# A change to a kernel

A Trainium2 kernel in raw Bass. Each change is traced through the code before it is run; then its result is given, and at the end why.

## The inputs

From the reference program:

~~~python
D_MODEL = 1024
BATCH = 1
SEQ = 256
DEPTH = 2
CTX_LEN = 256
GRID_W = 64
Q_BLOCK = 128
ROPE_THETA = 10000.0
EPS = 1e-6
MLA_HEADS = 6
MLA_Q_RANK = 256
MLA_KV_RANK = 128
MLA_NOPE = 64
MLA_ROPE = 32
MLA_V = 64
MLA_WIDTH = MLA_HEADS * MLA_V
GQA_HEADS = 6
GQA_KV_HEADS = 2
GQA_HEAD_DIM = 64
GQA_WIDTH = GQA_HEADS * GQA_HEAD_DIM
CONV_CH = 256
CONV_K = 31
MIX_WIDTH = MLA_WIDTH + GQA_WIDTH + CONV_CH
L_MLA_KV = 0
L_MLA_KR = L_MLA_KV + MLA_KV_RANK
L_GQA_K = L_MLA_KR + MLA_ROPE
L_GQA_V = L_GQA_K + GQA_KV_HEADS * GQA_HEAD_DIM
KV_COLS = L_GQA_V + GQA_KV_HEADS * GQA_HEAD_DIM
OFF_MLA_Q = 0
OFF_KV = OFF_MLA_Q + MLA_Q_RANK
OFF_GQA_Q = OFF_KV + KV_COLS
OFF_CONV = OFF_GQA_Q + GQA_WIDTH
OFF_GATE = OFF_CONV + 2 * CONV_CH
IN_COLS = OFF_GATE + MIX_WIDTH
N_MIXERS = 3
DA_HEADS = 8
DA_HEAD_DIM = 64
DA_V_DIM = 2 * DA_HEAD_DIM
ROPE_F = DA_HEAD_DIM // 4
FN_GROUPS = 8
FN_GROUP_DIM = D_MODEL // FN_GROUPS
HY_ORDER = 2
HY_EMB = 33
HY_BANDS = (HY_EMB - 1) // 2
def setup_inputs(seed=0):
    out = dict(first_inputs(seed))
    for name, value in second_inputs(seed + 1).items():
        if name != "x":
            out[name + "_2"] = value
    return out
def setup_inputs(seed=0):
    import zlib
    import numpy as np
    out = dict(_drawn_inputs(seed))
    spreads = {}
    factors = {'ctx': 3.001,
     'norm_w': 5.288,
     'b_mod': 4.539,
     'mla_q_norm': 7.526,
     'mla_kv_norm': 8.0,
     'gqa_q_norm': 8.0,
     'gqa_k_norm': 8.0,
     'conv_dw_b': 8.0,
     'conv_ln_w': 8.0,
     'conv_ln_b': 8.0,
     'conv_pw_b': 8.0,
     'norm1_g_2': 8.0,
     'norm2_g_2': 3.69,
     'attn_lq1_2': 5.543,
     'attn_lk1_2': 8.0,
     'attn_subln_g_2': 8.0,
     'fnet_b_o_2': 7.095,
     'final_g_2': 2.839}
    for name, (base, spread) in spreads.items():
        noise = np.random.default_rng([zlib.crc32(name.encode()), seed]).standard_normal(out[name].shape)
        drawn = base * np.exp(spread * noise) if base else spread * noise
        out[name] = __import__('jax').numpy.asarray(drawn.astype(out[name].dtype))
    for name, factor in factors.items():
        out[name] = (out[name] * factor).astype(out[name].dtype)
    return out
~~~

## The kernel

This version passes the check below. Parts that the changes do not touch are left out, as marked.

~~~python
from contextlib import ExitStack
import math
import numpy as np
import concourse.bass as bass
from concourse import mybir
F32 = mybir.dt.float32
F32R = mybir.dt.float32r
I32 = mybir.dt.int32
U32 = mybir.dt.uint32
ALU = mybir.AluOpType
ACT = mybir.ActivationFunctionType
AX_X = mybir.AxisListType.X
P = 128
D = 1024
KT = D // P
LAT = 256
TOK = 512
EPS = 1e-6
# ... lines 19 to 25 left out
ROW = LAT + 2 * PAD
# ... lines 27 to 30 left out
FF_TILES = D_FF // P
EXPERTS = 8
SLOTS = 128
OVER = 3
FAR = 4096.0
LAM_INIT = 0.8 - 0.6 * math.exp(0.0)
SLOT = 4096
RING = 4
FRONT_RING = 3
MOE_RING = 7
HALF = SLOT // 2
HI_RING = 3
FF_CHUNKS = D_FF // 512
R_NORM, R_N1, R_N2, R_FB, R_FINAL, R_FINAL2, R_C, R_BMOD, R_ADA, R_ALL = 0, 2, 4, 6, 7, 8, 9, 13, 19, 31
S_MQ, S_MKV, S_GQ, S_GK, S_DWB, S_LNW, S_LNB, S_PWB, S_SUB, S_ALL = 0, 4, 6, 8, 10, 14, 18, 22, 26, 27
T_ID, T_SEL, T_PART, T_RED, T_EPS, T_ROW, T_FRONT = 0, 128, 136, 137, 142, 143, 160
T_ONES, T_ROT, T_ROT32 = 160, 288, 416
T_COS, T_SIN, T_COS32, T_SIN32 = 448, 704, 960, 1216
T_DFT, T_DFTC, T_DFTS, T_IOTA, T_UPPER, T_ALL = 1472, 1728, 2240, 2752, 3008, 3136
# ... lines 50 to 99 left out
    def next(self):
        b, n = self.g % 8, self.g // 8
        self.g += 1
        return b, n
    def skip(self, n):
        self.g += n
# ... lines 106 to 135 left out
def build(nc, a, table, out, dumps=None):
    chunks = weight_chunks(a)
    index = {}
    for i, (name, _) in enumerate(chunks):
# ... lines 140 to 144 left out
    landed_at, earlier, total, loads = [], [], [0] * RING, [0] * RING
    for i, (_, parts) in enumerate(chunks):
# ... lines 147 to 151 left out
    with ExitStack() as ctx:
        def sb(name, shape, dt=F32):
            return ctx.enter_context(nc.sbuf_tensor(name, shape, dt))
        def sem(name):
            return ctx.enter_context(nc.semaphore(name))
        S_SCRATCH = 21400
        with ExitStack() as under:
            ring, H, modrow, scratch = [under.enter_context(nc.sbuf_tensor(name, shape, F32)) for name, shape in (
                ("ring", [P, RING * SLOT]), ("H", [P, KT, TOK]), ("modrow", [P, 2, 512]), ("scratch", [P, S_SCRATCH]))]
            X = under.enter_context(nc.sbuf_tensor("X", [P, KT, TOK], F32))
        ring_r, H_r, modrow_r, scratch_r = [sb(name, shape, F32R) for name, shape in (
            ("ring_r", [P, RING * SLOT]), ("H_r", [P, KT * TOK]), ("modrow_r", [P, KT, P]), ("scratch_r", [P, S_SCRATCH]))]
        X_r = sb("X_r", [P, KT, TOK], F32R)
        tab = sb("tab", [P, T_ALL])
        vec = sb("vec", [P, KT, 32])
        svec = sb("svec", [P, 32])
        taps = sb("taps", [P, 2, 2 * CONV_K])
        mod = [sb(f"mod{m}", [P, (24, 24, 48, 48)[m], 2]) for m in range(4)]
        cond = sb("cond", [P, 2, KT, 34])
        root = sb("root", [P, 4, 48])
# ... lines 172 to 179 left out
        nmax = sb("nmax", [P, 2, 2])
        rsum = sb("rsum", [P, 2, 2])
        rinv = sb("rinv", [P, 4, 2])
        def view(off, *shape, memory=scratch):
            n = int(np.prod(shape))
            assert off + n <= S_SCRATCH, (off, shape)
            v = memory[:, off:off + n]
            if len(shape) == 2:
                return v.rearrange("p (a b) -> p a b", a=shape[0])
            if len(shape) == 3:
                return v.rearrange("p (a b c) -> p a b c", a=shape[0], b=shape[1])
            return v
# ... lines 192 to 207 left out
        UP_FLAT = view(14848, 4 * ROW)
# ... lines 209 to 239 left out
        M0 = (MOE_RING - RING) * SLOT
        H2T = view(M0, 2, D)
# ... lines 242 to 257 stand in the diff
        MX = view(R0 + 16, 2, 8)
        IXF = view(R0 + 48, 2, 8)
        OH1 = view(R0 + 64, 2, 8)
        OH2 = view(R0 + 80, 2, 8)
        MASK = view(R0 + 96, 2, 8)
        GW = view(R0 + 112, 2, 8)
        DIF = view(R0 + 128, 2)
        EXD = view(R0 + 130, 2)
        G1 = view(R0 + 132, 2)
        G2 = view(R0 + 134, 2)
        POSM = view(R0 + 136, 2, 8)
        NMSK = view(R0 + 152, 2, 8)
        OVR = view(R0 + 168, 1)
# ... lines 271 to 276 stand in the diff
        ident = tab[:, T_ID:T_ID + P]
        ones = tab[:, T_ONES:T_ONES + P]
        rot = tab[:, T_ROT:T_ROT + P]
        rot32 = tab[64:96, T_ROT32:T_ROT32 + 32]
        cos, sin = tab[:, T_COS:T_COS + LAT], tab[:, T_SIN:T_SIN + LAT]
        cos32, sin32 = tab[64:96, T_COS32:T_COS32 + LAT], tab[64:96, T_SIN32:T_SIN32 + LAT]
        bank_ready = [sem(f"bank_ready{b}") for b in range(8)]
        bank_taken = [sem(f"bank_taken{b}") for b in range(8)]
        pass_ready = [sem(f"pass_ready{b}") for b in range(8)]
        pass_taken = [sem(f"pass_taken{b}") for b in range(8)]
# ... lines 287 to 300 left out
        squares_ready = sem("squares_ready")
        sums_ready = sem("sums_ready")
        seed_ready = sem("seed_ready")
# ... lines 304 to 326 left out
        list_ready = sem("list_ready")
        pick_ready = sem("pick_ready")
# ... lines 329 to 335 stand in the diff
        tokens_landed = sem("tokens_landed")
        slot_rows_ready = sem("slot_rows_ready")
        row_turn = sem("row_turn")
# ... lines 339 to 346 stand in the diff
            return TOK if l == 0 else LAT
        def streams(n):
# ... lines 349 to 372 left out
        def unit1(l, u):
            per = 4 if l == 0 else 2
# ... lines 375 to 380 left out
        def squares(i):
            if i == 5:
                return H[:, :, LAT:TOK]
            return view(6144 if i in (1, 2) else 10752 if i < 5 else 12288 if i < 7 else 2048, KT, TOK)
# ... lines 385 to 439 left out
        def raw1(n, memory):
            name, l, c0, c1 = HALVES1[n]
            s0, width = slots[index[name][l]] * SLOT, WIDTH1.get(name, 512)
            w = memory[:, s0:s0 + KT * width].rearrange("p (k n) -> p k n", k=KT)
            return w[:, 4 * c1:4 * c1 + 4, :] if c0 is None else w[:, :, c0:c1]
        def high1(n):
            name, l, c0, c1 = HALVES1[n]
            rows, width = (4, 512) if c0 is None else (KT, c1 - c0)
            o = FRONT_RING * SLOT + n % 2 * HALF
# ... lines 449 to 455 stand in the diff
            s, off = moe_slots[h // 2 % MOE_RING], h % 2 * HALF
            memory, s = (in_ring, s) if s < RING else (in_scratch, s - RING)
            return memory[:, s * SLOT + off:s * SLOT + off + HALF]
# ... lines 459 to 485 left out
        OUT = view(0, 2, D)
# ... lines 487 to 511 left out
        def _(sp):
            sp.dma_start(xin[:, 0:2, :], a["x"][0].rearrange("(t p) d -> p t d", p=P)).then_inc(x_landed, 16)
            sp.dma_start(xin[:, 2:4, :], a["ctx"][0].rearrange("(t p) d -> p t d", p=P)).then_inc(x_landed, 16)
            for i, (_, parts) in enumerate(chunks):
# ... lines 516 to 520 left out
                if i == len(FIRST) * 2 + 1:
                    sp.dma_start(tab[:, T_FRONT:T_ALL], table[:, T_FRONT:T_ALL]).then_inc(table_rest_landed, 16)
# ... lines 523 to 548 left out
        def _(pool):
            for dst, src in small_loads[1::2]:
                pool.dma_start(dst, src).then_inc(vectors2_landed, 16)
# ... lines 552 to 558 stand in the diff
                pool.dma_start(token_rows[1 + P * tt:1 + P * tt + P, :], H2T[:, tt, :]).then_inc(rows_stored, 16)
            pool.wait_ge(rows_stored, 32)
            pool.wait_ge(list_ready, 1)
            passes = pool.value_load(LIST[0:1, 12:13], min_val=EXPERTS, max_val=EXPERTS + OVER)
            with pool.Fori(0, passes) as j:
                pool.wait_ge(slot_rows_ready, j + 1)
                pool.sem_inc(row_turn, 1)
# ... lines 566 to 571 stand in the diff
            taken_chunks = [0]
            release = []
            counts = {"h": 0, "h hi": 0, "sums": 0, "roots": 0, "mixed": 0, "half": 0}
            def product(out_, w, x_, first, last):
                m = nc.tensor.matmul(out_, w, x_, start=first, stop=last)
                if release and not last:
                    m.then_inc(release.pop(0), 1)
                return m
# ... lines 580 to 582 left out
            def start():
                b, n = t.next()
                if n:
                    pe.wait_ge(bank_taken[b], n)
                return b, n
            def group(parts, out_of, paced=None):
# ... lines 589 to 593 left out
                m.then_inc(bank_ready[b], 1)
# ... lines 595 to 601 left out
            def transposes(parts):
                b, _ = start()
                for dst, src, n in parts(bank[b]):
                    m = nc.tensor.transpose(dst, src, ident[0:n, 0:n])
                m.then_inc(bank_ready[b], 1)
            row_turn = {}
# ... lines 608 to 987 left out
            for n, (name, half) in enumerate(FF_HALVES):
                pe.wait_ge(lo_ready, SPLIT1 + n + 1)
                hi, lo = ff_high(n), ff_half(n, ring_r)
                if name.startswith("w2"):
# ... lines 992 to 995 left out
                    for k in range(FF_TILES // 2):
                        kk = FF_TILES // 2 * half + k
# ... lines 998 to 1017 left out
            for g in range(KT):
# ... lines 1019 to 1024 left out
                last.then_inc(bank_ready[b], 1)
# ... lines 1026 to 1041 left out
            for k in range(KT):
# ... lines 1043 to 1045 left out
                if k == KT - 1:
                    last.then_inc(bank_ready[rb], 1)
            pe.wait_ge(bank_taken[rb], rn + 1)
            for tt in range(2):
                group([(HIDDEN[:, P * tt:P * tt + P], tab[:, T_SEL:T_SEL + EXPERTS])], lambda bk: bk[:, 0:EXPERTS])
            for i in range(4):
# ... lines 1052 to 1057 stand in the diff
            group([(ones, MASK[:, 0, :]), (upper, MASK[:, 1, :])], lambda bk: bk[:, 0:EXPERTS])
            group([(MASK[:, tt, :], tab[:, T_ONES:T_ONES + 1]) for tt in range(2)], lambda bk: bk[0:EXPERTS, 0:1])
            counted = t.g - 1
            def gather_half(half):
# ... lines 1062 to 1066 left out
                last.then_inc(pass_ready[5 + half], 1)
# ... lines 1068 to 1071 left out
            for b in (5, 6):
                pe.sem_inc(pass_taken[b], 1)
            for _ in range(HI_RING):
                pe.sem_inc(hi_used, 1)
            pe.wait_ge(pick_ready, 1)
            gather_half(0)
            for _ in range(RANK_SKIP):
                b, _ = start()
                pe.sem_inc(bank_ready[b], 1)
                pe.sem_inc(bank_taken[b], 1)
# ... lines 1082 to 1087 left out
            nc.tensor.matmul(bank[b][0:1, 0:OVER], tab[0:EXPERTS, T_PART:T_PART + 1], SELR[0:EXPERTS, :],
                             start=True, stop=True)
            nc.tensor.matmul(bank[b][0:1, 3:4], tab[0:EXPERTS, T_ONES:T_ONES + 1], OVR[0:EXPERTS, :],
# ... lines 1091 to 1097 stand in the diff
            def turn_gathered(j):
                pe.wait_ge(tokens_landed, j * 16 + 16)
                for half in range(2):
                    pe.wait_ge(pass_taken[5 + half], j + 2)
                    for k in range(4):
# ... lines 1103 to 1108 stand in the diff
                    h, _, kind, i, _ = next(halves)
                    assert (kind, i) == (kind_, i_)
# ... lines 1111 to 1113 left out
                    for bank_ in ((3, 4) if by_bank else (None,)):
# ... lines 1115 to 1119 left out
                        for n_, (b, x_, (row, c0), _) in enumerate(these):
                            ends = last and b not in [q[0] for q in these[n_ + 1:]]
                            m = product(bank[b][:, :], x_[0], lo[:, row, c0:c0 + 512], False, ends)
                            if ends:
                                m.then_inc(pass_ready[b], 1)
                    if kind == "w2" and not last:
                        m.then_inc(hi_used, 1)
                    else:
                        release.append(hi_used)
                def up(b, kind, i):
                    for half in range(2):
                        ks = range(4 * half, 4 * half + 4)
                        half_products(kind, i, [(b, (HE[:, kk, :], HE_LO[:, kk, :]), (kk % 4, 0), kk == 0)
# ... lines 1133 to 1151 stand in the diff
                    if i < FF_CHUNKS:
                        pe.wait_ge(pass_taken[0], j * 7 + (i + 1))
                        up(0, "w1", i)
# ... lines 1155 to 1161 stand in the diff
                        pe.wait_ge(pass_taken[7], j + 2)
                        for tt in range(2):
                            last = nc.tensor.matmul(bank[7][:, 0:1], PICK[:, 0, tt, :], tab[:, T_ROW + tt:T_ROW + tt + 1],
# ... lines 1165 to 1174 stand in the diff
                                turn_gathered(j)
                            half_products("w2", i - 1, [
                                (3 + half, [x_[:, (i - 1) % 2, 2 * wh + q, :] for x_ in (HT, HT_LO)],
                                 (q, 512 * half), i == 1 and wh == 0 and q == 0)
# ... lines 1179 to 1208 stand in the diff
            t = Turns()
            chained = [0]
            counts = {"scaled": 0}
            def link(ins):
                chained[0] += 1
                ins.then_inc(act_chain, 1)
                act.wait_ge(act_chain, chained[0])
            act.dma_start(tab[:, 0:T_FRONT], table[:, 0:T_FRONT]).then_inc(table_landed, 16)
            for dst, src in small_loads[::2]:
                act.dma_start(dst, src).then_inc(vectors_landed, 16)
            def take(func, dst, src, b, n, **kw):
                act.wait_ge(bank_ready[b], n + 1)
                nc.scalar.activation(dst, src, func, **kw).then_inc(bank_taken[b], 1)
            def mix_high(k, t0, t1, b, n):
                act.wait_ge(bank_taken[b], n + 1)
                nc.scalar.activation(H_HI[:, k, t0:t1], GATE[:, k, t0:t1], ACT.Copy).then_inc(mix_hi, 1)
            def copy_and_square(dst, dsq, src, b, n):
                act.wait_ge(bank_ready[b], n + 1)
                nc.scalar.activation(dst, src, ACT.Copy)
                nc.scalar.activation(dsq, src, ACT.Square).then_inc(bank_taken[b], 1)
# ... lines 1229 to 1232 left out
            def seed(columns):
                b, n = t.next()
                act.wait_ge(bank_ready[b], n + 1)
                nc.scalar.activation(root[:, 1, 0:columns], bank[b][:, 0:columns], ACT.Abs_reciprocal_sqrt,
                                     bias=tab[:, T_EPS:T_EPS + 1]).then_inc(seed_ready, 1)
            def square(i, k, written):
                n_tok = norm_params(i)[0]
                if written:
                    act.wait_ge(bank_taken[written[k][0]], written[k][1] + 1)
                nc.scalar.activation(squares(i)[:, k, 0:n_tok], X[:, k, 0:n_tok], ACT.Square).then_inc(squares_ready, 1)
# ... lines 1243 to 1247 left out
            def norm(i, written, ahead=lambda k: None, after_seed=lambda: None, between=lambda: None):
# ... lines 1249 to 1260 left out
                if i in (1, 3):
                    for s, t0, t1 in streams(n_tok):
                        for k in range(KT):
# ... lines 1264 to 1268 left out
                            nc.scalar.activation((HHI if i == 1 else HHI2)[:, k, t0:t1], H[:, k, t0:t1], ACT.Identity,
                                                 bias=mod[m][:, shift * KT + k, s:s + 1]).then_inc(h_hi_ready, 1)
# ... lines 1271 to 1339 left out
                def gates(half):
                    for j in (2 * half, 2 * half + 1):
                        b, n = t.next()
                        take(ACT.Silu, GATE[:, j, 0:nq], bank[b][:, 0:nq], b, n)
# ... lines 1344 to 1462 left out
            for what, u in attention_steps(2 * DA_HEADS, FILL[2]):
# ... lines 1464 to 1467 left out
                elif what == "exps":
                    for i, (b, n) in enumerate(score_turns[u]):
                        act.wait_ge(max_ready, 72 + 2 * u + i + 1)
                        nc.scalar.activation(PR2[:, u % 2, i, :], bank[b][:, :], ACT.Exp,
                                             bias=nmax[:, u % 2, i:i + 1], accum_out=rsum[:, u % 2, i:i + 1])\
# ... lines 1473 to 1476 left out
                elif what == "values":
# ... lines 1478 to 1483 left out
                    if u in (HEADS_AHEAD, 2 * DA_HEADS - 1):
                        act.wait_ge(bank_taken[b], n + 1)
                        units = slice(0, HEADS_AHEAD) if u == HEADS_AHEAD else slice(HEADS_AHEAD, 2 * DA_HEADS)
                        nc.scalar.activation(ssq[:, 1, units], ssq[:, 0, units], ACT.Abs_reciprocal_sqrt, scale=1.0 / P,
                                             bias=tab[:, T_EPS:T_EPS + 1]).then_inc(heads_seed, 1)
            for g in range(4):
                b, n = t.next()
                take(ACT.Identity, H[:, 2 * g:2 * g + 2, 0:LAT], bank[b][:, :].rearrange("p (h q) -> p h q", h=2), b, n,
                     scale=subg[:, 0:1])
# ... lines 1493 to 1497 left out
            for n, (name, half) in enumerate(FF_HALVES):
# ... lines 1499 to 1511 left out
                elif name.startswith("w3"):
                    used = [t.next(), t.next()]
                    for j, (b, bn) in enumerate(used):
                        act.wait_ge(bank_ready[b], bn + 1)
                        nc.scalar.activation(HID[:, n - 1 + j, :], bank[b][:, 0:LAT], ACT.Copy).then_inc(part_ready, 1)
# ... lines 1517 to 1530 left out
            for g in range(KT):
                b, n = t.next()
                if g % 2 == 0:
                    take(ACT.Copy, H[:, g, 0:LAT], bank[b][:, 0:LAT], b, n)
            norm(6, x_tiles())
            b, n = t.next()
            take(ACT.Copy, HIDDEN[:, 0:LAT], bank[b][:, 0:LAT], b, n)
            t.skip(2)
# ... lines 1539 to 1544 stand in the diff
            def split_high(j, i):
                if i % 2 == 0:
# ... lines 1547 to 1549 left out
                nc.scalar.activation(HI_PARTS[i % HI_RING], raw_half(i), ACT.Copy).then_inc(hi_ready, 1)
            split_high(0, 0)
            def tokens_high(turn):
                for half in range(2):
                    act.wait_ge(pass_ready[5 + half], turn)
                    nc.scalar.activation(HE[:, 4 * half:4 * half + 4, :],
# ... lines 1556 to 1561 stand in the diff
                for what, i in moe_events():
                    if what == "split":
                        split_high(j, i)
                    elif what == "tokens":
# ... lines 1566 to 1600 stand in the diff
            t = Turns()
            v = nc.vector
            chained = [0]
            counts = {"roots": 0, "rope": 0, "h hi": 0, "mixed": 0}
            mod_last = {}
            def link(ins):
                chained[0] += 1
                ins.then_inc(dve_chain, 1)
                dve.wait_ge(dve_chain, chained[0])
            def ready():
                b, n = t.next()
                dve.wait_ge(bank_ready[b], n + 1)
                return b, n
            def written(b, n):
                dve.wait_ge(bank_taken[b], n + 1)
# ... lines 1616 to 1623 left out
            def mod_add(m, part, turn):
                b, n = turn
                dve.wait_ge(bank_ready[b], n + 1)
# ... lines 1627 to 1633 left out
            def roots(columns):
                y, p_, r = (root[:, i, 0:columns] for i in range(1, 4))
# ... lines 1636 to 1642 left out
            def add_squares(i, k):
# ... lines 1644 to 1647 left out
                total = v.tensor_tensor(squares(i)[:, k, 0:n_tok], squares(i)[:, k, 0:n_tok],
# ... lines 1649 to 1653 left out
            def norm(i, x_written):
                n_tok, m, scale, shift, r = norm_params(i)
# ... lines 1656 to 2037 left out
            for s in range(RING, MOE_RING):
                dve.sem_inc(weights_used[s], 1)
# ... lines 2040 to 2051 left out
            for g in range(KT):
                if g % 2:
                    b, n = ready()
                    v.tensor_copy(H[:, g, 0:LAT], bank[b][:, 0:LAT]).then_inc(bank_taken[b], 1)
                else:
                    t.skip(1)
            x = residual(3, 2, LAT, None, 6)
            norm(6, x)
            iota = tab[:, T_IOTA:T_IOTA + 256]
            t.skip(1)
# ... lines 2062 to 2068 stand in the diff
            v.tensor_tensor(DIF, MX[:, :, 1], MX[:, :, 0], ALU.subtract).then_inc(diff_ready, 1)
            v.max_index(IXU[:, 0, :], MX[:, 0, :], LG[:, 0, :])
            link(v.max_index(IXU[:, 1, :], MX[:, 1, :], LG[:, 1, :]))
            link(v.tensor_copy(IXF, IXU[:, :, :]))
            for tt in range(2):
                v.tensor_scalar(OH1[:, tt, :], iota[:, 0:EXPERTS], IXF[:, tt, 0:1], None, ALU.is_equal)
                last = v.tensor_scalar(OH2[:, tt, :], iota[:, 0:EXPERTS], IXF[:, tt, 1:2], None, ALU.is_equal)
            link(last)
            v.tensor_tensor(MASK, OH1, OH2, ALU.add).then_inc(mask_ready, 1)
# ... lines 2078 to 2094 left out
            for tt in range(2):
                last = v.tensor_scalar(GW[:, tt, :], OH1[:, tt, :], G1[:, tt:tt + 1], None, ALU.mult)
            link(last)
            for tt in range(2):
                last = v.scalar_tensor_tensor(GW[:, tt, :], OH2[:, tt, :], G2[:, tt:tt + 1], GW[:, tt, :],
                                              ALU.mult, ALU.add)
            link(last)
# ... lines 2102 to 2107 stand in the diff
            written(b, n)
            v.tensor_scalar(SELR[0:EXPERTS, :], iota[0:EXPERTS, 0:OVER], RNK[0:EXPERTS, :], OVR[0:EXPERTS, :],
                            ALU.is_equal, ALU.mult).then_inc(sel_ready, 1)
            link(v.memset(LISTF[0:1, :], 0.0))
            v.tensor_copy(LISTF[0:1, 0:EXPERTS], iota[0:1, 0:EXPERTS])
            v.memset(LISTF[0:1, 16 + EXPERTS:16 + EXPERTS + OVER], float(SLOTS))
            def tokens_low(turn, halves=(0, 1)):
                for half in halves:
                    dve.wait_ge(tokens_hi_ready, turn * 2 + (half - 1))
                    ks = slice(4 * half, 4 * half + 4)
                    v.tensor_tensor(HE_LO[:, ks, :], bank[5 + half][:, :].rearrange("p (k s) -> p k s", k=4),
                                    HE[:, ks, :].bitcast(F32), ALU.subtract).then_inc(pass_taken[5 + half], 1)
# ... lines 2120 to 2127 left out
            def split_low(j, i):
                dve.wait_ge(hi_ready, j * HALVES + (SPLIT_BEFORE + i + 1))
                v.tensor_tensor(low_half(i), raw_half(i), HI_PARTS[i % HI_RING].bitcast(F32),
                                ALU.subtract).then_inc(lo_ready, 1)
            split_low(0, 0)
            dve.wait_ge(list_ready, 1)
            passes = dve.value_load(LIST[0:1, 12:13], min_val=EXPERTS, max_val=EXPERTS + OVER)
            def pick(e, off):
# ... lines 2136 to 2143 stand in the diff
                    if what == "split":
                        split_low(j, i)
                    elif what == "tokens":
# ... lines 2147 to 2162 stand in the diff
                        dve.wait_ge(hidden_hi_ready, j * 7 + (FF_TILES + i + 1))
                        v.tensor_tensor(HT_LO[:, i % 2, :, :],
# ... lines 2165 to 2207 stand in the diff
        'mla_w_ukv', 'gqa_q_norm', 'gqa_k_norm', 'conv_dw_w', 'conv_dw_b', 'conv_ln_w', 'conv_ln_b', 'conv_pw_w',
# ... lines 2209 to 2227 left out
~~~

## The check

Each version is built for the chip and then run in the instruction-level simulator with its race detector on. The run must end, and the outputs must be finite and agree with the reference within bounds. A version can fail by a data race, a semaphore race, a deadlock, NaN or inf, wrong values, a read of memory that it has not written, or a refusal by the build. The simulator fills memory that was never written with NaN and refuses most reads of bytes that still belong to an earlier tile. The race detector takes semaphore waits and drains, with what follows from them, as order. Queue order serves between TensorE's matmuls and transposes, except in the row-tile case below; on another engine it does not order a compute instruction's write after an earlier compute instruction's read, whatever the distance. It also counts as data races, when nothing orders them, two engines on one PSUM bank and 32-partition quadrant, reads included; two matmuls from different row tiles of one tiling mode into one bank and quadrant; and two Pool instructions in which different Q7 cores both read or both write the same 16 partitions, the cores being counted from each operand's start partition. A wait on an engine's compute instruction covers its earlier compute instructions. Most reads of SBUF or PSUM bytes last written under another tensor's name are refused, padding included.

## Change 1, to the kernel above

~~~diff
--- before.py
+++ after.py
@@ -242,16 +242,20 @@
         HE = view(M0 + 2048, KT, SLOTS, memory=scratch_r)
         HE_LO = modrow_r[:, :, :]
         PICK = view(M0 + 3072, 2, 2, P)
-        PLACE = view(M0 + 3584, LAT, memory=scratch_r)
-        slot_gate = sb("slot_gate", [P, 1])
+        slot_gate = sb("slot_gate", [P, 2])
         slot_row = sb("slot_row", [P, 1], I32)
+        result_row = sb("result_row", [P, 1], I32)
+        RESULT = H2T[:, 1, :]
+        result_rows = nc.dram_tensor("result_rows", (1 + 2 * LAT, D), F32).ap()
+        X_ROWS = X[:, :, LAT:TOK]
+        GATE_WIDE, FINAL_WIDE = X[:, 0:4, 0:LAT], X[:, 4:8, 0:LAT]
+        CHOSEN = view(4096, 2, 2, D)
         GATHERED = H2T[:, 0, :]
         token_rows = nc.dram_tensor("token_rows", (1 + LAT, D), F32).ap()
         SIL = cond[:, :, :, :].rearrange("p a b c -> p (a b c)")[:, 0:512]
         HIDDEN = view(M0 + 3840, 512)
         HT = view(M0 + 4352, 2, 4, SLOTS, memory=scratch_r)
         HT_LO = view(M0 + 5376, 2, 4, SLOTS, memory=scratch_r)
-        Y_HI, Y_LO = X_r[:, 0:4, LAT:TOK], X_r[:, 4:8, LAT:TOK]
         HI_PARTS = [H_r[:, 0:HALF], H_r[:, HALF:2 * HALF], view(M0 + 6400, HALF, memory=scratch_r)]
         R0 = M0 + 6400 + HALF
         LG = view(R0, 2, 8)
@@ -271,6 +275,8 @@
         RNK = view(R0 + 169, 1)
         SELR = view(R0 + 170, 3)
         LISTF = view(R0 + 173, 32)
+        RESULT_ROWS = view(R0 + 205, 2, 8)
+        RESULT_COL = view(R0 + 221, 2)
         IXU = sb("IXU", [P, 2, 8], U32)
         LIST = sb("LIST", [1, 32], I32)
         bank = [ctx.enter_context(nc.psum_tensor(f"bank{b}", [P, 512], F32)) for b in range(8)]
@@ -329,7 +335,6 @@
         hi_ready = sem("hi_ready")
         lo_ready = sem("lo_ready")
         hi_used = sem("hi_used")
-        y_hi_ready = sem("y_hi_ready")
         zeros_set = sem("zeros_set")
         zero_row_stored = sem("zero_row_stored")
         rows_stored = sem("rows_stored")
@@ -339,8 +344,14 @@
         tokens_hi_ready = sem("tokens_hi_ready")
         hidden_hi_ready = sem("hidden_hi_ready")
         moe_added = sem("moe_added")
-        final_scaled = sem("final_scaled")
+        result_stored = sem("result_stored")
+        wide_ready = sem("wide_ready")
+        wide_taken = sem("wide_taken")
+        chosen_landed = [sem(f"chosen_landed{tt}") for tt in range(2)]
+        sum_ready = sem("sum_ready")
         final_root = sem("final_root")
+        final_ready = sem("final_ready")
+        final_rest_ready = sem("final_rest_ready")
         stored = sem("stored")
         block = ctx.enter_context(nc.Block())
         def queries(l):
@@ -449,7 +460,6 @@
             return ring_r[:, o:o + rows * width].rearrange("p (k n) -> p k n", k=rows)
         SPLIT_BEFORE = SPLIT1 + len(FF_HALVES)
         RANK_SKIP = 0
-        COMBINED = ((2, 8, 8), (1, 8, 8), (3, 2, 2), (4, 2, 2))
         HALVES = 2 * len(moe_order())
         assert HALVES % HI_RING == 0 and len(moe_order()) % MOE_RING == 0
         def half_slot(h, in_ring, in_scratch):
@@ -552,7 +562,9 @@
             nc.gpsimd.memset(UP_FLAT, 0.0).then_inc(zeros_set, 1)
             pool.wait_ge(zeros_set, 1)
             pool.dma_start(token_rows[0:1, :], UP_FLAT[0:1, 0:D]).then_inc(zero_row_stored, 16)
+            pool.dma_start(result_rows[0:1, :], UP_FLAT[0:1, 0:D]).then_inc(result_stored, 16)
             pool.wait_ge(zero_row_stored, 16)
+            pool.wait_ge(result_stored, 16)
             nc.gpsimd.memset(UP_FLAT, 0.0).then_inc(pads_clear, 1)
             pool.wait_ge(pass_taken[7], 1)
             for tt in range(2):
@@ -566,6 +578,17 @@
                 pool.indirect_dma_start(GATHERED, None, token_rows[:, :],
                                         bass.IndirectOffsetOnAxis(ap=slot_row[:, 0:1], axis=0))\
                     .then_inc(tokens_landed, 16)
+                pool.wait_ge(pass_taken[4], j + 2)
+                pool.sem_inc(row_turn, 1)
+                pool.indirect_dma_start(result_rows[:, :],
+                                        bass.IndirectOffsetOnAxis(ap=result_row[:, 0:1], axis=0), RESULT, None)\
+                    .then_inc(result_stored, 16)
+            pool.wait_ge(result_stored, passes * 16 + 16)
+            pool.sem_inc(row_turn, 1)
+            for tt in range(2):
+                for choice in range(2):
+                    r = 1 + LAT * choice + P * tt
+                    pool.dma_start(CHOSEN[:, tt, choice, :], result_rows[r:r + P, :]).then_inc(chosen_landed[tt], 16)
         @block.tensor
         def _(pe):
             t = Turns()
@@ -1052,6 +1075,10 @@
                 tt, half = i // 2, i % 2
                 transposes(lambda bk: [(bk[:, P * k:P * k + P], H[:, 4 * half + k, P * tt:P * tt + P], P)
                                        for k in range(4)])
+            for i in range(4):
+                tt, half = i // 2, i % 2
+                transposes(lambda bk: [(bk[:, P * k:P * k + P], X[:, 4 * half + k, P * tt:P * tt + P], P)
+                                       for k in range(4)])
             pe.wait_ge(mask_ready, 1)
             upper = tab[:, T_UPPER:T_UPPER + P]
             group([(upper, MASK[:, 0, :])], lambda bk: bk[:, 0:EXPERTS])
@@ -1091,7 +1118,19 @@
                              start=True, stop=True).then_inc(bank_ready[b], 1)
             for g in range(t.g - 8, t.g):
                 pe.wait_ge(bank_taken[g % 8], g // 8 + 1)
-            for b in (0, 1, 2, 3, 4, 7):
+            for b in (2, 3, 4, 7):
+                pe.sem_inc(pass_taken[b], 1)
+            for i in range(4):
+                if i >= 2:
+                    pe.wait_ge(wide_taken, i - 1)
+                for k in range(4):
+                    kk = 4 * (i % 2) + k
+                    column = mod[3][:, 5 * KT + kk, 0:1] if i < 2 else vec[:, kk, R_FINAL2:R_FINAL2 + 1]
+                    last = nc.tensor.matmul(bank[i % 2][:, P * k:P * k + P], column.broadcast_to([P, P]), ident,
+                                            start=True, stop=True)
+                last.then_inc(wide_ready, 1)
+            pe.wait_ge(wide_taken, 4)
+            for b in (0, 1):
                 pe.sem_inc(pass_taken[b], 1)
             pe.wait_ge(list_ready, 1)
             passes = pe.value_load(LIST[0:1, 12:13], min_val=EXPERTS, max_val=EXPERTS + OVER)
@@ -1103,6 +1142,16 @@
                         f = P * (4 * half + k)
                         last = nc.tensor.transpose(bank[5 + half][:, P * k:P * k + P], GATHERED[:, f:f + P], ident)
                     last.then_inc(pass_ready[5 + half], 1)
+            def gates():
+                for c, of in enumerate(((1, lambda tt: tab[:, T_ONES:T_ONES + 1]),
+                                        (0, lambda tt: RESULT_COL[:, tt:tt + 1]))):
+                    for tt in range(2):
+                        last = nc.tensor.matmul(bank[7][:, c:c + 1], PICK[:, of[0], tt, :], of[1](tt),
+                                                start=tt == 0, stop=tt == 1)
+                        if release:
+                            last.then_inc(release.pop(0), 1)
+                last.then_inc(pass_ready[7], 1)
+            gates()
             with pe.Fori(0, passes) as j:
                 halves = iter(half_chunks())
                 def half_products(kind_, i_, parts, last, by_bank=False):
@@ -1133,19 +1182,12 @@
                                                 for kk in ks], half == 1)
                     release.append(weights_used[moe_slots[at[kind, i] % MOE_RING]])
                 def turn_hidden(i):
-                    pe.wait_ge(pass_taken[1], j * 8 + (i + 1))
-                    pe.wait_ge(pass_taken[2], j * 8 + i)
+                    pe.wait_ge(pass_taken[1], j * 7 + (i + 1))
+                    pe.wait_ge(pass_taken[2], j * 7 + i)
                     for q in range(4):
                         last = nc.tensor.transpose(bank[2][:, P * q:P * q + P], HIDDEN[:, P * q:P * q + P], ident)
                     last.then_inc(pass_ready[2], 1)
                 at = {c: n_ for n_, c in enumerate(moe_order())}
-                pe.wait_ge(pass_taken[7], j + 1)
-                for tt in range(2):
-                    nc.tensor.transpose(bank[7][:, P * tt:P * tt + P], PICK[:, 0, tt, :], ident)
-                for tt in range(2):
-                    last = nc.tensor.matmul(bank[7][:, LAT:LAT + 1], PICK[:, 1, tt, :], tab[:, T_ONES:T_ONES + 1],
-                                            start=tt == 0, stop=tt == 1)
-                last.then_inc(pass_ready[7], 1)
                 pe.wait_ge(pass_taken[5], j + 2)
                 pe.wait_ge(pass_taken[6], j + 2)
                 for i in range(FF_CHUNKS + 1):
@@ -1155,7 +1197,7 @@
                     if 0 < i < FF_CHUNKS:
                         turn_hidden(i)
                     if i < FF_CHUNKS:
-                        pe.wait_ge(pass_taken[1], j * 8 + (i + 1))
+                        pe.wait_ge(pass_taken[1], j * 7 + (i + 1))
                         up(1, "w3", i)
                     if i == 0:
                         pe.wait_ge(pick_ready, j + 2)
@@ -1165,10 +1207,10 @@
                                                     start=tt == 0, stop=tt == 1)
                         last.then_inc(pass_ready[7], 1)
                     if i:
-                        pe.wait_ge(pass_taken[2], j * 8 + (i + 1))
+                        pe.wait_ge(pass_taken[2], j * 7 + (i + 1))
                         if i == 1:
-                            pe.wait_ge(pass_taken[3], j * 2 + 1)
-                            pe.wait_ge(pass_taken[4], j * 2 + 1)
+                            pe.wait_ge(pass_taken[3], j + 1)
+                            pe.wait_ge(pass_taken[4], j + 1)
                         for wh in range(2):
                             if i == FF_CHUNKS - 1 and wh == 1:
                                 turn_hidden(FF_CHUNKS)
@@ -1179,30 +1221,9 @@
                                 for q in range(2) for half in range(2)], i == FF_CHUNKS and wh == 1,
                                 i == FF_CHUNKS and wh == 1)
                         release.append(weights_used[moe_slots[at["w2", i - 1] % MOE_RING]])
-                for n, (b, per, use) in enumerate(COMBINED):
-                    if n % 2 == 0:
-                        pe.wait_ge(pass_taken[3 + n // 2], j * 2 + 2)
-                    if b in (1, 2):
-                        pe.wait_ge(pass_taken[b], j * per + use)
-                    for kk in range(2):
-                        out_ = bank[b][:, LAT * kk:LAT * kk + LAT]
-                        product(out_, Y_HI[:, n, P * kk:P * kk + P], PLACE, True, False)
-                        last = product(out_, Y_LO[:, n, P * kk:P * kk + P], PLACE, False, True)
-                    last.then_inc(pass_ready[b], 1)
+                pe.wait_ge(pass_taken[7], j + 2)
+                gates()
                 assert not release
-            sum_banks = [start()[0] for _ in range(2)]
-            for k in range(KT):
-                pe.wait_ge(squares_ready, KT * 7 + k + 1)
-                for tt, b in enumerate(sum_banks):
-                    last = product(bank[b][:, 0:1], squares(7)[:, k, P * tt:P * tt + P], tab[:, T_RED:T_RED + 1],
-                                   k == 0, k == KT - 1)
-                    if k == KT - 1:
-                        last.then_inc(bank_ready[b], 1)
-            for i in range(4):
-                tt, half = i // 2, i % 2
-                pe.wait_ge(final_scaled, 4 * (half + 1))
-                transposes(lambda bk: [(bk[:, P * k:P * k + P], H[:, 4 * half + k, P * tt:P * tt + P], P)
-                                       for k in range(4)])
             turn_log["pe"] = t.g
         @block.scalar
         def _(act):
@@ -1539,6 +1560,9 @@
             for i in range(4):
                 b, n = t.next()
                 take(ACT.Copy, H2T[:, i // 2, 512 * (i % 2):512 * (i % 2) + 512], bank[b][:, :], b, n)
+            for i in range(4):
+                b, n = t.next()
+                take(ACT.Copy, X_ROWS[:, 2 * i:2 * i + 2, :], bank[b][:, :].rearrange("p (a c) -> p a c", a=2), b, n)
             act.wait_ge(diff_ready, 1)
             nc.scalar.activation(EXD, DIF, ACT.Exp).then_inc(expdiff_ready, 1)
             t.skip(2 + 1 + RANK_SKIP + 1 + 1)
@@ -1556,6 +1580,12 @@
                                          bank[5 + half][:, :].rearrange("p (k s) -> p k s", k=4),
                                          ACT.Copy).then_inc(tokens_hi_ready, 1)
             tokens_high(1)
+            for i in range(4):
+                wide = (GATE_WIDE, FINAL_WIDE)[i // 2]
+                act.wait_ge(wide_ready, i + 1)
+                nc.scalar.activation(wide[:, 2 * (i % 2):2 * (i % 2) + 2, :],
+                                     bank[i % 2][:, :].rearrange("p (a c) -> p a c", a=2),
+                                     ACT.Copy).then_inc(wide_taken, 1)
             act.wait_ge(list_ready, 1)
             passes = act.value_load(LIST[0:1, 12:13], min_val=EXPERTS, max_val=EXPERTS + OVER)
             with act.Fori(0, passes) as j:
@@ -1566,35 +1596,28 @@
                         tokens_high(j + 2)
                     elif what == "silu":
                         act.wait_ge(pass_ready[0], j * 7 + (i + 1))
-                        act.wait_ge(pass_taken[1], j * 8 + (i + 1))
+                        act.wait_ge(pass_taken[1], j * 7 + (i + 1))
                         nc.scalar.activation(SIL, bank[0][:, :], ACT.Silu).then_inc(pass_taken[0], 1)
                     elif what == "hidden":
-                        act.wait_ge(pass_ready[2], j * 8 + (i + 1))
+                        act.wait_ge(pass_ready[2], j * 7 + (i + 1))
                         nc.scalar.activation(HT[:, i % 2, :, :],
                                              bank[2][:, :].rearrange("p (k s) -> p k s", k=4),
                                              ACT.Copy).then_inc(hidden_hi_ready, 1)
-                for half in range(2):
-                    act.wait_ge(pass_ready[3 + half], j * 2 + 1)
-                    nc.scalar.activation(Y_HI[:, 2 * half:2 * half + 2, :],
-                                         bank[3 + half][:, :].rearrange("p (a b) -> p a b", a=2), ACT.Identity,
-                                         scale=slot_gate[:, 0:1]).then_inc(y_hi_ready, 1)
-            act.wait_ge(moe_added, 1)
-            for k in range(KT):
-                square(7, k, None)
             for tt in range(2):
-                b, n = t.next()
-                act.wait_ge(bank_ready[b], n + 1)
-                nc.scalar.activation(root[:, 1, tt:tt + 1], bank[b][:, 0:1], ACT.Abs_reciprocal_sqrt,
-                                     bias=tab[:, T_EPS:T_EPS + 1]).then_inc(seed_ready, 1)
-            act.wait_ge(final_root, 1)
-            for i in range(4):
-                b, n = t.next()
-                if i % 2 == 0:
-                    take(ACT.Identity, OUT[:, i // 2, 0:512], bank[b][:, :], b, n, scale=root[:, 3, i // 2:i // 2 + 1])
-            for g in range(t.g - 4, t.g):
-                act.wait_ge(bank_taken[g % 8], g // 8 + 1)
-            act.dma_start(out[0].rearrange("(t p) d -> p t d", p=P), OUT).then_inc(stored, 16)
-            act.wait_ge(stored, 16)
+                act.wait_ge(sum_ready, tt + 1)
+                nc.scalar.activation(OUT[:, tt, :], CHOSEN[:, tt, 0, :], ACT.Square, accum_out=root[:, 0, tt:tt + 1])\
+                    .then_inc(squares_ready, 1)
+                act.wait_ge(squares_ready, KT * 7 + tt + 1)
+                nc.scalar.activation(root[:, 1, tt:tt + 1], root[:, 0, tt:tt + 1], ACT.Abs_reciprocal_sqrt,
+                                     scale=1.0 / D, bias=tab[:, T_EPS:T_EPS + 1]).then_inc(seed_ready, 1)
+            for tt in range(2):
+                act.wait_ge(final_root, tt + 1)
+                nc.scalar.activation(OUT[:, tt, 0:512], CHOSEN[:, tt, 1, 0:512], ACT.Identity,
+                                     scale=root[:, 3, tt:tt + 1]).then_inc(final_ready, 1)
+                act.wait_ge(final_ready, tt + 1)
+                act.wait_ge(final_rest_ready, tt + 1)
+                act.dma_start(out[0, P * tt:P * tt + P, :], OUT[:, tt, :]).then_inc(stored, 16)
+            act.wait_ge(stored, 32)
             turn_log["act"] = t.g
         @block.vector
         def _(dve):
@@ -2062,7 +2085,7 @@
             for tt in range(2):
                 b, n = ready()
                 v.tensor_copy(LG[:, tt, :], bank[b][:, 0:EXPERTS]).then_inc(bank_taken[b], 1)
-            t.skip(4)
+            t.skip(8)
             written(b, n)
             v.max(MX[:, 0, :], LG[:, 0, :])
             link(v.max(MX[:, 1, :], LG[:, 1, :]))
@@ -2102,6 +2125,11 @@
             for tt in range(2):
                 v.tensor_scalar(PICK[:, 1, tt, :], iota[:, 0:P], POSM[:, tt, 0:1], GW[:, tt, 0:1],
                                 ALU.is_equal, ALU.mult)
+            for tt in range(2):
+                last = v.tensor_scalar(RESULT_ROWS[:, tt, :], OH2[:, tt, :], float(LAT),
+                                       tab[:, T_ROW + tt:T_ROW + tt + 1], ALU.mult, ALU.add)
+            link(last)
+            v.tensor_copy(RESULT_COL, RESULT_ROWS[:, :, 0])
             t.skip(RANK_SKIP)
             b, n = ready()
             v.tensor_copy(RNK[0:EXPERTS, :], bank[b][0:EXPERTS, 0:1]).then_inc(bank_taken[b], 1)
@@ -2136,8 +2164,10 @@
                 for tt in range(2):
                     col = POSM[:, tt, bass.ds(e, 1)]
                     v.tensor_scalar(PICK[:, 0, tt, :], tab[:, bass.ds(off + T_IOTA, P)], col, None, ALU.is_equal)
-                    last = v.tensor_scalar(PICK[:, 1, tt, :], tab[:, bass.ds(off + T_IOTA, P)], col,
-                                           GW[:, tt, bass.ds(e, 1)], ALU.is_equal, ALU.mult)
+                    v.tensor_scalar(PICK[:, 1, tt, :], tab[:, bass.ds(off + T_IOTA, P)], col,
+                                    GW[:, tt, bass.ds(e, 1)], ALU.is_equal, ALU.mult)
+                for tt in range(2):
+                    last = v.tensor_copy(RESULT_COL[:, tt:tt + 1], RESULT_ROWS[:, tt, bass.ds(e, 1)])
                 last.then_inc(pick_ready, 1)
             with dve.Fori(0, passes) as j:
                 for what, i in moe_events():
@@ -2147,16 +2177,18 @@
                         tokens_low(j + 2)
                     elif what == "gates":
                         dve.wait_ge(pass_ready[7], j * 2 + 1)
-                        v.tensor_copy(slot_gate[:, :], bank[7][:, LAT:LAT + 1])
-                        v.tensor_copy(PLACE, bank[7][:, 0:LAT]).then_inc(pass_taken[7], 1)
+                        dve.wait_ge(pass_taken[4], j + 1)
+                        v.tensor_copy(slot_gate[:, :], bank[7][:, 0:2]).then_inc(pass_taken[7], 1)
                         e = dve.value_load(LIST[0:1, bass.ds(j + 1, 1)], min_val=0, max_val=EXPERTS - 1)
                         off = dve.value_load(LIST[0:1, bass.ds(j + 17, 1)], min_val=0, max_val=SLOTS)
                         pick(e, off)
                     elif what == "rows":
                         dve.wait_ge(pass_ready[7], j * 2 + 2)
                         v.tensor_copy(slot_row[:, :], bank[7][:, 0:1]).then_inc(slot_rows_ready, 1)
+                        dve.wait_ge(result_stored, j * 16 + 16)
+                        v.tensor_copy(result_row[:, :], slot_gate[:, 1:2])
                     elif what == "multiply":
-                        dve.wait_ge(pass_ready[1], j * 8 + (i + 1))
+                        dve.wait_ge(pass_ready[1], j * 7 + (i + 1))
                         dve.wait_ge(pass_taken[0], j * 7 + (i + 2))
                         v.tensor_tensor(HIDDEN, SIL, bank[1][:, :], ALU.mult).then_inc(pass_taken[1], 1)
                     elif what == "hidden":
@@ -2165,43 +2197,28 @@
                                         bank[2][:, :].rearrange("p (k s) -> p k s", k=4),
                                         HT[:, i % 2, :, :].bitcast(F32), ALU.subtract).then_inc(pass_taken[2], 1)
                 for half in range(2):
-                    dve.wait_ge(y_hi_ready, j * 2 + (half + 1))
-                    v.scalar_tensor_tensor(Y_LO[:, 2 * half:2 * half + 2, :],
-                                           bank[3 + half][:, :].rearrange("p (a b) -> p a b", a=2), slot_gate[:, 0:1],
-                                           Y_HI[:, 2 * half:2 * half + 2, :].bitcast(F32), ALU.mult, ALU.subtract)\
+                    dve.wait_ge(pass_ready[3 + half], j + 1)
+                    v.scalar_tensor_tensor(RESULT[:, 512 * half:512 * half + 512].rearrange("p (a c) -> p a c", a=2),
+                                           bank[3 + half][:, :].rearrange("p (a c) -> p a c", a=2), slot_gate[:, 0:1],
+                                           GATE_WIDE[:, 2 * half:2 * half + 2, :], ALU.mult, ALU.mult)\
                         .then_inc(pass_taken[3 + half], 1)
-                dve.wait_ge(pass_taken[4], j * 2 + 1)
-                for n_, (b, per, use) in enumerate(COMBINED):
-                    dve.wait_ge(pass_ready[b], j * per + use)
-                    for kk in range(2):
-                        k = 2 * n_ + kk
-                        last = v.scalar_tensor_tensor(X[:, k, 0:LAT], bank[b][:, LAT * kk:LAT * kk + LAT],
-                                                      mod[3][:, 5 * KT + k, 0:1], X[:, k, 0:LAT], ALU.mult, ALU.add)
-                    last.then_inc(pass_taken[b], 1)
-            link(v.memset(nmax[:, :, :], 0.0))
-            v.memset(nmax[:, :, :], 0.0).then_inc(moe_added, 1)
-            dve.wait_ge(moe_added, 1)
-            for k in range(KT):
-                v.tensor_scalar(H[:, k, 0:LAT], X[:, k, 0:LAT], vec[:, k, R_FINAL2:R_FINAL2 + 1], None, ALU.mult)\
-                    .then_inc(final_scaled, 1)
-            y, p_, r = (root[:, i, 0:2] for i in range(1, 4))
-            sum_turns = [ready() for _ in range(2)]
-            dve.wait_ge(seed_ready, counts["roots"] + 2)
-            link(v.scalar_tensor_tensor(p_, y, -0.5, y, ALU.mult, ALU.mult))
-            for tt, (b, n) in enumerate(sum_turns):
-                v.scalar_tensor_tensor(p_[:, tt:tt + 1], bank[b][:, 0:1], EPS, p_[:, tt:tt + 1], ALU.add, ALU.mult)\
-                    .then_inc(bank_taken[b], 1)
-            for b, n in sum_turns:
-                written(b, n)
-            v.scalar_tensor_tensor(r, p_, 1.5, y, ALU.add, ALU.mult).then_inc(final_root, 1)
-            dve.wait_ge(final_root, 1)
-            for i in range(4):
-                if i % 2:
-                    b, n = ready()
-                    v.tensor_scalar(OUT[:, i // 2, 512:1024], bank[b][:, :], r[:, i // 2:i // 2 + 1], None, ALU.mult)\
-                        .then_inc(bank_taken[b], 1)
-                else:
-                    t.skip(1)
+            wide = "p (a c) -> p a c"
+            for tt in range(2):
+                total, scaled = (CHOSEN[:, tt, i, :].rearrange(wide, a=4) for i in range(2))
+                dve.wait_ge(chosen_landed[tt], 32)
+                link(v.tensor_tensor(total, total, scaled, ALU.add))
+                v.tensor_tensor(total, total, X_ROWS[:, 4 * tt:4 * tt + 4, :], ALU.add).then_inc(sum_ready, 1)
+                dve.wait_ge(sum_ready, tt + 1)
+                v.tensor_tensor(scaled, total, FINAL_WIDE, ALU.mult).then_inc(moe_added, 1)
+            for tt in range(2):
+                dve.wait_ge(seed_ready, counts["roots"] + tt + 1)
+                mean, y, p_, r = (root[:, i, tt:tt + 1] for i in range(4))
+                link(v.scalar_tensor_tensor(p_, y, -0.5 / D, y, ALU.mult, ALU.mult))
+                link(v.scalar_tensor_tensor(p_, mean, D * EPS, p_, ALU.add, ALU.mult))
+                v.scalar_tensor_tensor(r, p_, 1.5, y, ALU.add, ALU.mult).then_inc(final_root, 1)
+                dve.wait_ge(final_root, tt + 1)
+                v.tensor_scalar(OUT[:, tt, 512:D], CHOSEN[:, tt, 1, 512:D], r, None, ALU.mult)\
+                    .then_inc(final_rest_ready, 1)
             turn_log["dve"] = t.g
         assert len(set(turn_log.values())) == 1, turn_log
 _INS = ['x', 'c', 'ctx', 'c_ctx', 'norm_w', 'w_mod', 'b_mod', 'w_in', 'mla_q_norm', 'mla_w_uq', 'mla_kv_norm',
~~~

### Trace

1. The hunks in order.
- Views: PLACE, Y_HI and Y_LO go. `slot_gate` becomes [P,2]. `result_row`, RESULT (H2T[:,1]), DRAM `result_rows` (513 rows), X_ROWS, GATE_WIDE, FINAL_WIDE and CHOSEN are new.
- RESULT_ROWS and RESULT_COL follow LISTF. Semaphores are swapped and COMBINED goes.
- Pool: a zero row, a scatter per pass, then four loads.
- PE: four X transposes, wide rows in banks 0/1, `gates()` on bank 7, the combine and final sums removed, counts of 8 become 7 and counts of 2 become 1.
- ACT: X_ROWS, wide copies, new final norm.
- DVE: `t.skip(8)`, RESULT_ROWS, RESULT_COL in pick, `result_row`, the RESULT product, new tail.

2. Space. M0 = 3*4096 = 12288 and R0 = 12288+6400+2048 = 20736. LISTF ends at R0+205. RESULT_ROWS takes 205..221 and RESULT_COL 221..223, ending at 20959 < 21400. CHOSEN is 4096..8192. RESULT is 13312..14336, below HE at 14336. No overlap among the live ones.

3. Turns. PE adds four turns, ACT adds four `t.next()`, and DVE skips 8 instead of 4. The removed tail had 2+4 on all three, so `turn_log` agrees. ACT's later skip of 5 still matches two rank groups, the count, the rank and the selection. The last-eight wait now covers those five plus X turns 2 to 4. The H2T copies are earlier ACT instructions, covered by the wait, so `pass_taken[7]` still tells Pool that H2T is complete.

4. Do the shifted banks meet the fixed banks 5 and 6? `gather_half(0)` writes bank 5 before the rank turns, and every later turn moves by four banks. If a rank turn now fell on 5 or 6 it would overwrite tokens before `tokens_high(1)`. The absolute turn number, and lines 1068-1071 and 1082-1087, are left out, so this cannot be settled. RANK_SKIP exists to move these turns and stays 0. It remains an open risk.

5. X_ROWS. Turn i gives tt=i//2, half=i%2, and 512 features go to X_ROWS[:,2i:2i+2]. Token tile 0 fills 0:4 and tile 1 fills 4:8. DVE wrote X before the H that PE consumed, so PE's read follows. The names are all `X`, and Y_HI under X_r is gone, so no bytes change name.

6. Wide rows. lhsT is one column repeated, rhs is ident, so out[m,n] = column[n]. Both are SBUF fp32 and the output is 128 columns of one bank. i=0,1 use banks 0,1 after all turns are taken; i=2 waits `wide_taken` 1 and i=3 waits 2. ACT overwrites X[:, :, 0:LAT] only after `wide_ready`, which PE gives after its X transposes. PE waits `wide_taken` 4 before freeing banks 0/1, which also orders GATE_WIDE ahead of the passes. ACT first needs `tokens_high(1)`; the gathers belong ahead of this in PE, though the second call is among left-out lines.

7. The first `gates()`: who orders PICK[:,1] and RESULT_COL? DVE writes both before the RNK copy, whose `bank_taken` PE waited for. RESULT_ROWS to RESULT_COL has `link(last)` between. Column 0 of bank 7 is the gate, column 1 the row. The second group's start clears bits, not the finished column 0.

8. Bank 7 counts. `pass_ready[7]` is 1 before pass 0, 2 at rows, 3 at its end; pass 1 waits 3 and 4; pass 7 waits 15 and 16. `pass_taken[7]` is 1, then 2 after the gates of pass 0, and PE waits j+2. Closing `gates()` could overwrite column 0 before the slot_row copy, which has no `pass_taken[7]`. However, PE has waited `tokens_landed` in `turn_gathered`, and Pool issues that gather only after `slot_rows_ready`. Ordered. The next pick waits for `pass_ready[7]`, so PICK and RESULT_COL are not rewritten under PE.

9. slot_gate. DVE's rewrite waits `pass_taken[4]` j+1, its own previous result instruction, covering the earlier reads. The read for `result_row` follows `pass_ready[7]` j*2+2, which PE gives after `pass_taken[7]` j+2: a semaphore path, so the same-engine stale read does not arise.

10. Scatter. Pool waits `pass_taken[4]` j+2 (1 from PE, one per pass). DVE orders RESULT half 0, half 1 and `result_row` before it. `result_stored` is 16 after the zero row and 32 after pass 0. DVE in pass 1 waits 32 before changing `result_row`, hence before RESULT too. With 8 passes the final wait is 144. No cycle: in pass j+1 DVE signals `slot_rows_ready` before waiting for the scatter, which Pool has already been able to issue. RESULT against the H2T store: `rows_stored` 32 precedes the gather, which reaches DVE through tokens.

11. Row coverage. T_ROW indexes `token_rows`, so it is token+1. First choice gives 1..256, second adds 256 through OH2, giving 257..512. Each token/choice lands in one slot, overflow passes included. Empty slots go to row 0 repeatedly; the Trainium skill's DMA page says one duplicate's data lands, and row 0 is never loaded.

12. Pass counts with FF_CHUNKS = 7. Bank 1: the first `turn_hidden(1)` waits 2, which is 1 plus multiply 0. Bank 2: waits 1, then 2 after its DVE read. Pass 7 starts from 49+1 = 50, matching 1+49. Banks 3/4 are made ready once per pass and taken once; pass 1 waits 2. ACT, DVE and PE all use 7.

13. Release. After the last w2, hi_used and weights_used are appended. `gates()` pops both on its first two matmuls, so `assert not release` holds. Its final matmul carries only `pass_ready[7]`.

14. CHOSEN over weight slot 5. The last scatter follows DVE's `pass_ready[4]`, which follows every PE product and so the splits. Loads run ahead for an unused pass? Lines 523-548 are left out; the wait on `result_stored` does not speak of SP. Old squares(7) at 2048..6144 lay in slots 4 and 5 too, so a whole-slot prefetch there would already have met it.

15. Tail. Each `chosen_landed` gets two DMAs, 32. `link` separates the adds, `sum_ready` the product. Sum is y1+y2+x, with gating in RESULT. `squares_ready` 57 and 58 follow 56. Newton: -0.5/D*y² times (sum+D*EPS), plus 1.5, times y: correct. ACT's second OUT write follows its Square through `seed_ready` and `final_root`; the DMA waits both halves. `stored` 32 ends it.

16. Weighing. Every traced count and order closes. What remains is the bank of the shifted rank turns, on unseen lines, and repeated scatter row 0. The riskiest new access is the scatter's reuse of RESULT and `result_row`, closed by `dve.wait_ge(result_stored, j * 16 + 16)`. The forecast is a pass, with reserve for the bank shift.

Verdict before the run: it passes the check (chance of passing: 70 in 100).

### Result

The version passed the check. It also gave the right result on a Trainium2 chip.

## Why change 1 passed

A near version failed with a semaphore race:

~~~text
SemaphoreRace: DVE (I-12504) increments semaphore 205:final_ready from 2 to 3 and is not ordered after Activation (I-9596)'s wait for it >= 2, which can be met by Activation (I-9594) (incremented it to 2) and also by this update: on hardware the wait may pass after either.
~~~

From that version to this one:

~~~diff
--- before.py
+++ after.py
@@ -352,4 +352,5 @@
         final_root = sem("final_root")
         final_ready = sem("final_ready")
+        final_rest_ready = sem("final_rest_ready")
         stored = sem("stored")
         block = ctx.enter_context(nc.Block())
@@ -1614,5 +1615,6 @@
                 nc.scalar.activation(OUT[:, tt, 0:512], CHOSEN[:, tt, 1, 0:512], ACT.Identity,
                                      scale=root[:, 3, tt:tt + 1]).then_inc(final_ready, 1)
-                act.wait_ge(final_ready, 2 * tt + 2)
+                act.wait_ge(final_ready, tt + 1)
+                act.wait_ge(final_rest_ready, tt + 1)
                 act.dma_start(out[0, P * tt:P * tt + P, :], OUT[:, tt, :]).then_inc(stored, 16)
             act.wait_ge(stored, 32)
@@ -2216,5 +2218,6 @@
                 v.scalar_tensor_tensor(r, p_, 1.5, y, ALU.add, ALU.mult).then_inc(final_root, 1)
                 dve.wait_ge(final_root, tt + 1)
-                v.tensor_scalar(OUT[:, tt, 512:D], CHOSEN[:, tt, 1, 512:D], r, None, ALU.mult).then_inc(final_ready, 1)
+                v.tensor_scalar(OUT[:, tt, 512:D], CHOSEN[:, tt, 1, 512:D], r, None, ALU.mult)\
+                    .then_inc(final_rest_ready, 1)
             turn_log["dve"] = t.g
         assert len(set(turn_log.values())) == 1, turn_log
~~~

The easiest place to break is the join before each output store. ACT scales `OUT[:, tt, 0:512]`, DVE scales `OUT[:, tt, 512:D]`, and ACT may issue `act.dma_start(out[0, P * tt:P * tt + P, :], OUT[:, tt, :])` only after both. This version gives each half its own counter: only ACT raises `final_ready`, only DVE raises `final_rest_ready`, and each is waited to `tt + 1`.

The near version let both engines raise `final_ready` and waited for `2 * tt + 2`. For tile 0 the wait for 2 was meant to count one ACT and one DVE increment. ACT emits both seeds before its first scaling and never holds DVE back afterwards, so DVE can finish both of its halves. DVE's two increments alone then reach 2 while ACT's scaling of tile 0 is still in flight, and the store could read an unfinished half. The message names this fault: DVE I-12504 takes the count from 2 to 3, unordered with ACT's wait for 2, which I-9594 or this update can meet. The rule behind the message: an increment that a wait did not count, but by which the wait can also be met, must be ordered after that wait or after the increments that the wait counted. The bad store itself was not run. The passing run, in the simulator and on the chip, agrees.

The trace in hindsight. Step 15 decided the tail, but with "the DMA waits both halves" only; it never asked which increments could meet each wait, which is the property the near run shows at risk. Steps 7 to 10 closed the gate, row and scatter reuse with printed lines, and the recounts hold: 15 and 16 for pass 7, 144 for eight passes, 57 and 58 for `squares_ready`. Step 4 left the shifted rank turns on banks 5 and 6 open; the result settles it for this kernel. Step 14's prefetch doubt rested on left-out lines and is settled likewise. Step 11 took the contents of `T_ROW` and the overflow placement from unprinted lines, and step 12 took FF_CHUNKS as 7 from the multipliers.

To carry over. Where a change makes one engine wait for work of two engines, check whether one producer, running a trip ahead, can fill the count alone; if it can, a summed threshold on a shared semaphore does not prove that both finished.
